# A change to a kernel

A Trainium2 kernel in raw Bass for eight cores. Each change is traced through the code before it is run; then its result is given, and at the end why.

## The inputs

From the reference program:

~~~python
D_MODEL = 1024
BATCH = 16
SEQ = 2048
DEPTH = 1
DEC_BATCH = 8
DEC_SEQ = 2048
PAST_LEN = 128
N_HEADS = 8
HEAD_DIM = 64
V_HEAD_DIM = 2 * HEAD_DIM
QK_WIDTH = 2 * N_HEADS * HEAD_DIM
V_WIDTH = N_HEADS * V_HEAD_DIM
N_FOURIER_GROUPS = 4
FOURIER_GROUP = 128
FOURIER_WIDTH = N_FOURIER_GROUPS * FOURIER_GROUP
IN_WIDTH = 2 * QK_WIDTH + V_WIDTH + FOURIER_WIDTH
N_BRANCHES = 2
D_FF = 4 * D_MODEL
ROPE_THETA = 10000.0
Q_BLOCK = 128
EPS = 1e-6
LAMBDA_STD = 0.1
kernel_name = "gated_diffattn_fnet_encoder"
def setup_inputs(seed: int = 0) -> dict:
    key = jax.random.key(seed)
    ks = jax.random.split(key, 20)
    f32 = jnp.float32
    def nrm(k, shape, scale):
        return jax.random.normal(k, shape, f32) * scale
    def gain(k, shape):
        return 1.0 + 0.02 * jax.random.normal(k, shape, f32)
    L = DEPTH
    return {
        "x_prompt": jax.random.normal(ks[0], (BATCH, SEQ, D_MODEL), f32),
        "x_sample": jax.random.normal(ks[1], (DEC_BATCH, DEC_SEQ, D_MODEL), f32),
        "g_mix": gain(ks[2], (L, D_MODEL)),
        "w_in": nrm(ks[3], (L, D_MODEL, IN_WIDTH), D_MODEL ** -0.5),
        "g_q": gain(ks[4], (L, HEAD_DIM)),
        "g_k": gain(ks[5], (L, HEAD_DIM)),
        "lam_q1": nrm(ks[6], (L, HEAD_DIM), LAMBDA_STD),
        "lam_k1": nrm(ks[7], (L, HEAD_DIM), LAMBDA_STD),
        "lam_q2": nrm(ks[8], (L, HEAD_DIM), LAMBDA_STD),
        "lam_k2": nrm(ks[9], (L, HEAD_DIM), LAMBDA_STD),
        "g_sub": gain(ks[10], (L, V_HEAD_DIM)),
        "w_attn_br": nrm(ks[11], (L, V_WIDTH, D_MODEL), V_WIDTH ** -0.5),
        "w_four_br": nrm(ks[12], (L, FOURIER_WIDTH, D_MODEL), FOURIER_WIDTH ** -0.5),
        "w_gate": nrm(ks[13], (L, D_MODEL, N_BRANCHES * D_MODEL), D_MODEL ** -0.5),
        "b_gate": nrm(ks[14], (L, N_BRANCHES * D_MODEL), 0.02),
        "w_out": nrm(ks[15], (L, D_MODEL, D_MODEL), D_MODEL ** -0.5),
        "g_mlp": gain(ks[16], (L, D_MODEL)),
        "w_up": nrm(ks[17], (L, D_MODEL, D_FF), D_MODEL ** -0.5),
        "w_down": nrm(ks[18], (L, D_FF, D_MODEL), D_FF ** -0.5),
    }
~~~

## The kernel

This version passes the check below. Parts that the changes do not touch are left out, as marked.

~~~python
import math
from contextlib import ExitStack
import numpy as np
import ml_dtypes
import concourse.bass as bass
import concourse.mybir as mybir
from concourse.bass_utils import run_bass_kernel_spmd
F32 = mybir.dt.float32
BF16 = mybir.dt.bfloat16
AF = mybir.ActivationFunctionType
ALU = mybir.AluOpType
AX = mybir.AxisListType
N_CORES = 8
SEQ = 2048
DM = 1024
NSEQ_CORE = 3
NT = SEQ // 128
NTC = SEQ // 512
EPS = 1e-6
LAMBDA_INIT = 0.8 - 0.6 * math.exp(-0.3 * 0)
ENGS = ("pe", "act", "dve", "pool", "sp")
EMBED_WAIT = True
SEM_LAT = 0.12
DMA_LAT = 1.8
DMA_BW = 0.36e6
TABLE_US = 1.3
def hpush(h, x):
    h.append(x)
    i = len(h) - 1
    while i > 0:
        p = (i - 1) // 2
        if h[p] <= x:
            break
        h[i] = h[p]
        i = p
    h[i] = x
# ... lines 37 to 54 left out
class Instr:
    __slots__ = ("eng", "fn", "deps", "is_dma", "sem", "target", "signal", "dur", "stream", "idx", "nbytes", "table", "succ", "npred", "ready", "end", "tag", "t0", "t1", "acc", "st", "why", "desc")
    def __init__(self, eng, fn, is_dma=False):
        self.eng = eng
        self.fn = fn
# ... lines 60 to 64 left out
        self.dur = 0.1
        self.stream = 0
        self.idx = 0
        self.nbytes = 0
        self.table = 0
# ... lines 70 to 78 left out
class Prog:
    def __init__(self, nc, stack):
        self.nc = nc
        self.stack = stack
# ... lines 83 to 89 left out
        for e in ("pe", "act", "dve", "pool"):
            self.eng_sem[e] = stack.enter_context(nc.semaphore("ms_" + e))
        self.dma_sems = {}
        self.slot_last = {}
    def _track(self, ins, reads, writes):
        deps = ins.deps
        for r in reads:
# ... lines 97 to 117 left out
        self.all.append(ins)
    def op(self, eng, fn, reads=(), writes=(), dur=0.1, table=0):
        ins = Instr(eng, fn)
        ins.dur = dur
        ins.table = table
        self._track(ins, reads, writes)
        return ins
    def dma(self, eng, fn, slot, reads=(), writes=(), nbytes=0, dur=0.5, after=()):
        ins = Instr(eng, fn, is_dma=True)
        ins.dur = dur
        ins.nbytes = nbytes
        if slot not in self.dma_sems:
            sem = self.stack.enter_context(self.nc.semaphore("dq%d" % len(self.dma_sems)))
            self.dma_sems[slot] = [sem, 0]
        ent = self.dma_sems[slot]
        ent[1] += 16
        ins.sem, ins.target = ent[0], ent[1]
        last = self.slot_last.get(slot)
        if last is not None:
            ins.deps.append((last, 1))
        self.slot_last[slot] = ins
        for a in after:
            ins.deps.append((a, 0))
        self._track(ins, reads, writes)
        return ins
    @staticmethod
    def _needed(ins, dep, kind):
        if dep.is_dma:
            return True
        if dep.eng == ins.eng and not ins.is_dma:
            return ins.eng != "pe"
        return True
# ... lines 150 to 160 left out
        table = [0]
        dma_free = [0.0]
        def prio(ins):
            if ins.eng == "pe":
                return (0 if ins.stream == 1 else 1, ins.idx)
            if ins.eng == "sp":
                return (0 if ins.nbytes < 0 else 1, ins.idx if ins.stream == 0 else ins.idx)
            return (0 if ins.stream == 0 else 1, ins.idx)
# ... lines 169 to 265 left out
                        elif ins.signal:
                            r.then_inc(ins.sem, 1)
                getattr(block, handles[e])(body)
CELL = 256
WN = 66560
NSLOT = 6
def wvc(lo, n):
    return [("w", c) for c in range(lo // CELL, (lo + n + CELL - 1) // CELL)]
def build_program(nseq, debug=False):
    nc = bass.Bass("TRN2", target_bir_lowering=False)
    def din(name, shape, dt):
        return nc.dram_tensor(name, list(shape), dt, kind="ExternalInput").ap()
    def dscr(name, shape, dt):
        return nc.dram_tensor(name, list(shape), dt, kind="Internal").ap()
# ... lines 280 to 287 left out
    vecs_d = din("vecs", [128, 20], F32)
    gbc_d = din("gbc", [2, 128, 1024], F32)
    gqk_d = din("gqk", [128, 4, 64], F32)
    lams_d = din("lams", [128, 4, 64], F32)
    cmat_d = din("cmat", [128, 3, 128], BF16)
    rope_d = din("rope", [128, 2, 16, 64], F32)
    dft_d = din("dft", [2, 2, 128, 8, 512], BF16)
    zodd_d = din("zodd", [128, 520], BF16)
    y_d = nc.dram_tensor("y", [nseq * SEQ, DM], F32, kind="ExternalOutput").ap()
    wb_gate = dscr("wb_gate", [4, 128, 4096], BF16)
    wb_attn = dscr("wb_attn", [2, 128, 4096], BF16)
    wb_four = dscr("wb_four", [1, 128, 4096], BF16)
    wb_out = dscr("wb_out", [2, 128, 4096], BF16)
    wb_up = dscr("wb_up", [8, 128, 4096], BF16)
    wb_down = dscr("wb_down", [8, 128, 4096], BF16)
    rt_d = dscr("rt", [16, 128, 256], F32)
    h_d = dscr("h", [nseq, 128, 8, SEQ], BF16)
    q_d = dscr("q", [nseq, 8, 128, SEQ], BF16)
    k_d = dscr("k", [nseq, 8, 128, SEQ], BF16)
    v_d = dscr("v", [nseq, 8, 128, SEQ], BF16)
    fr_d = dscr("fr", [nseq, 128, 4, SEQ], BF16)
    o_d = dscr("o", [nseq, 8, 128, SEQ], BF16)
    with ExitStack() as st:
        P = Prog(nc, st)
        def sb(name, shape, dt):
            return st.enter_context(nc.sbuf_tensor("sb_" + name, list(shape), dt))
        pall = st.enter_context(nc.psum_tensor("pall", [128, 8, 512], F32))
        cmat = sb("cmat", [128, 3, 128], BF16)
        zodd = sb("zodd", [128, 520], BF16)
        vecs = sb("vecs", [128, 20], F32)
        sm = sb("sm", [128, 96], F32)
        kb = [sb("kb%d" % i, [128, SEQ], BF16) for i in range(2)]
        vb = [sb("vb%d" % i, [128, SEQ], BF16) for i in range(2)]
        qz = [[sb("qz%d%d" % (i, m), [128, 1024], BF16) for m in range(2)] for i in range(2)]
        p0 = [sb("p0%d" % i, [128, SEQ], BF16) for i in range(3)]
        p1 = [sb("p1%d" % i, [128, SEQ], BF16) for i in range(2)]
        aT = [sb("aT%d" % i, [128, 2, SEQ], BF16) for i in range(3)]
        osb = sb("osb", [128, 512], F32)
        osq = sb("osq", [128, 512], BF16)
        ors = sb("ors", [128, 512], F32)
        oout = [sb("oout%d" % i, [128, 512], BF16) for i in range(2)]
        wr = sb("wr", [128, WN], BF16)
        onesm, ccm, nscm = [cmat[:, i, :] for i in range(3)]
        bg, gsub = vecs[:, 0:16], vecs[:, 16:17]
        epsc = sm[:, 0:1]
        neglam = sm[:, 1:2]
        gsub8 = sm[:, 2:3]
        def wvb(lo, n):
            return wr[:, lo:lo + n]
        def wvf(lo, n):
            return wr[:, lo:lo + n].bitcast(F32)
        def bank(i):
            return pall[:, i, :]
        def bres(i):
            return ("bank", i)
        def MM(out, lhsT, rhs, start, stop, reads, writes, n=512):
            P.op("pe", lambda e: e.matmul(out, lhsT=lhsT, rhs=rhs, start=start, stop=stop), reads, writes, dur=max(0.08, (n / 2.4 + 4) / 960.0))
        def ACT(out, in_, func, reads, writes, n, bias=None, scale=None, accum_out=None):
            kw = {}
            if bias is not None:
                kw["bias"] = bias
            if scale is not None:
                kw["scale"] = scale
            if accum_out is not None:
                kw["accum_out"] = accum_out
            tb = 2 if func == AF.Sigmoid else (1 if func in (AF.Exp, AF.Ln) else 0)
            r_ = P.op("act", lambda e: e.activation(out=out, in_=in_, func=func, **kw), reads, writes,
                      dur=(n + 205) / 1200.0 + (0.1 if accum_out is not None else 0.0), table=tb)
            r_.acc = accum_out is not None
            return r_
        def TT(out, in0, in1, op, reads, writes, n, fast=1, eng="dve"):
            return P.op(eng, lambda e: e.tensor_tensor(out=out, in0=in0, in1=in1, op=op), reads, writes, dur=(n / fast + 150) / 960.0)
        def STT(out, in0, scalar, in1, op0, op1, reads, writes, n):
            return P.op("dve", lambda e: e.scalar_tensor_tensor(out=out, in0=in0, scalar=scalar, in1=in1, op0=op0, op1=op1), reads, writes,
                        dur=(n + 200) / 960.0)
        def CP(out, in_, reads, writes, n, eng="dve"):
            if eng == "act":
                return ACT(out, in_, AF.Copy, reads, writes, n)
            return P.op(eng, lambda e: e.tensor_copy(out=out, in_=in_), reads, writes, dur=(n + 150) / 960.0)
        def DMA(q, out, in_, slot, reads, writes, nbytes, after=()):
            return P.dma(q, lambda e: e.dma_start(out=out, in_=in_), slot, reads=reads, writes=writes, nbytes=nbytes,
                         dur=0.55 if q == "sp" else 1.1, after=after)
        def DTR(out, in_, slot, reads, writes, tiles):
            return P.dma("sp", lambda e: e.dma_start_transpose(out=out, in_=in_), slot, reads=reads, writes=writes,
                         nbytes=-tiles * 5100, dur=0.1 + tiles * 0.019)
        DMA("sp", cmat[:], cmat_d, "c0", [], [("cmat",)], 98304)
        DMA("sp", vecs[:], vecs_d, "c1", [], [("vecs",)], 10240)
        DMA("sp", zodd[:], zodd_d, "c4", [], [("zodd",)], 133120)
        P.op("dve", lambda e: e.memset(epsc, EPS), [], [("sm", "eps")])
        for i in range(2):
            P.op("dve", lambda e, i=i: e.memset(qz[i][0][64:128, :], 0.0), [], [("qz", i, 0)], dur=1.2)
            P.op("dve", lambda e, i=i: e.memset(qz[i][1][0:64, :], 0.0), [], [("qz", i, 1)], dur=1.2)
        SL = 4096
        A_HT = 5 * SL
        HTN = 2064
        A_GB = A_HT + -(-8 * HTN // CELL) * CELL
        A_XA = (A_GB + 2048, A_GB + 4096)
        A_HB = (A_GB + 6144, A_GB + 7168)
        A_RT = (A_GB + 8192, A_GB + 8704)
        A_SQ = A_GB + 9216
        A_ZN = (A_SQ + 1024, A_SQ + 2048)
        A_T1 = A_SQ + 3072
        A_T2 = A_SQ + 4096
        A_QK = (A_SQ + 5120, A_SQ + 5632)
        A_ST = A_SQ + 6144
        A_VS = (A_ST + 8192, A_ST + 10240)
        assert A_VS[1] + 2048 <= WN
        F_E = A_GB
        F_O = F_E + 4096
        F_BS = (F_O + 4096, F_O + 5120)
        F_YC = F_O + 6144
        F_YS = F_YC + 2048
        F_WS = (F_YS + 2048, F_YS + 3072)
        F_FR = F_YS + 4096
        assert F_FR + 8192 <= WN
        D_O = NSLOT * SL
        D_H = D_O + 4096
        D_F = D_H + 4096
        D_MIX = D_F + 2048
        D_UT = D_MIX + 4096
        D_X1 = D_UT + 16384
        D_RL = (D_X1 + 8192, D_X1 + 8704)
        D_H2 = D_O
        D_GB = D_UT + 16384 - 2048
        D_HB = (D_UT + 16384 - 4096, D_UT + 16384 - 3072)
        assert D_RL[1] + 512 <= WN
        lt0 = A_ST
        lam_sb = wvf(lt0, 512).rearrange("p (a b) -> p a b", a=4)
        DMA("sp", lam_sb, lams_d, "c2", [], wvc(lt0, 512), 131072)
        gqk_sb = wvf(lt0 + 512, 512).rearrange("p (a b) -> p a b", a=4)
        DMA("sp", gqk_sb, gqk_d, "c3", [], wvc(lt0 + 512, 512), 131072)
        rp0 = lt0 + 1024
        DMA("sp", wvf(rp0, 4096).rearrange("p (a t n) -> p a t n", a=2, t=16), rope_d, "c5", [], wvc(rp0, 4096), 1048576)
        lt = wvf(A_SQ, 256)
        TT(lt[:, 0:64], lam_sb[:, 0, :], lam_sb[:, 1, :], ALU.mult, wvc(lt0, 512), wvc(A_SQ, 256), 64)
        TT(lt[:, 64:128], lam_sb[:, 2, :], lam_sb[:, 3, :], ALU.mult, wvc(lt0, 512), wvc(A_SQ, 256), 64)
        P.op("dve", lambda e: e.reduce_sum(out=sm[:, 4:5], in_=lt[:, 0:64], axis=AX.X), wvc(A_SQ, 256), [("sm", "l0")])
        P.op("dve", lambda e: e.reduce_sum(out=sm[:, 5:6], in_=lt[:, 64:128], axis=AX.X), wvc(A_SQ, 256), [("sm", "l1")])
        ACT(sm[:, 6:8], sm[:, 4:6], AF.Exp, [("sm", "l0"), ("sm", "l1")], [("sm", "e")], 2)
        TT(sm[:, 8:9], sm[:, 7:8], sm[:, 6:7], ALU.subtract, [("sm", "e")], [("sm", "d")], 1)
        P.op("dve", lambda e: e.tensor_scalar_add(out=neglam, in0=sm[:, 8:9], scalar1=-LAMBDA_INIT), [("sm", "d")], [("neglam",)])
        P.op("dve", lambda e: e.tensor_scalar_mul(out=gsub8, in0=gsub, scalar1=1.0 - LAMBDA_INIT), [("vecs",)], [("gsub8",)])
        rt0 = A_HT
        rts = wvf(rt0, 8192).rearrange("p (t k n) -> p t k n", t=16, k=4)
        rps = wvf(rp0, 4096).rearrange("p (a t n) -> p a t n", a=2, t=16)
        for kk, (which, a) in enumerate(((0, 0), (0, 1), (1, 0), (1, 1))):
            gv = gqk_sb[:, which * 2 + a, :].unsqueeze(1).to_broadcast([128, 16, 64])
            TT(rts[:, :, kk, :], rps[:, a], gv, ALU.mult, wvc(rp0, 4096) + wvc(lt0 + 512, 512), wvc(rt0, 8192), 1024)
        DMA("sp", rt_d.rearrange("t p n -> p t n"), wvf(rt0, 8192).rearrange("p (t n) -> p t n", t=16), "rtw", wvc(rt0, 8192), [("rt",)], 2097152)
        w_in_r = w_in_d.rearrange("(k p) n -> p k n", p=128)
        w_gate_r = w_gate_d.rearrange("(k p) n -> p k n", p=128)
        w_attn_r = w_attn_d.rearrange("(k p) n -> p k n", p=128)
# ... lines 440 to 456 left out
        ncv = [0]
        def convert(n, after):
            for _ in range(n):
                if conv:
                    dst, k, src, res = conv.pop(0)
                    DMA("pool", dst.rearrange("p (k n) -> p k n", k=k), src, ("cv", ncv[0] % 4), [], [res], 1 << 21, after=after)
                    ncv[0] += 1
        slot_n = [0]
        def wload(src, k, reads, q="sp", nslot=NSLOT, after=()):
            b = slot_n[0] % nslot
            slot_n[0] += 1
            dst = wvb(b * SL, SL)
            DMA(q, dst.rearrange("p (k n) -> p k n", k=k), src, ("ws", b, q), reads, wvc(b * SL, SL), 1 << (20 if q == "sp" else 21), after=after)
            return b
        wbn = [0]
        def wbank():
            b = wbn[0] % 3
            wbn[0] += 1
            return b
        def rstd_small(dst, src, reads, tag, scale, n):
            ACT(dst, src, AF.Ln, reads + [("sm", "eps")], [("sml", tag)], n, bias=epsc, scale=scale)
            ACT(dst, dst, AF.Exp, [("sml", tag)], [("smr", tag)], n, scale=-0.5)
        def stage_a(s):
            P.cur = 0
            P.tag = "A%d" % s
# ... lines 482 to 487 left out
            def norm_tile(t):
                i = t % 2
                xa = wvf(A_XA[i], 2048)
                hb = wvb(A_HB[i], 1024)
                c_xa, c_hb = wvc(A_XA[i], 2048), wvc(A_HB[i], 1024)
                DMA("sp", xa, x_d[r0 + t * 128:r0 + (t + 1) * 128, :], ("xa", i), [], c_xa, 524288)
                ACT(hb, xa, AF.Square, c_xa, c_hb + [("ssx", i)], 1024, accum_out=sm[:, 10 + i:11 + i])
                rstd_small(sm[:, 12 + i:13 + i], sm[:, 10 + i:11 + i], [("ssx", i)], ("x", i), 1.0 / DM, 1)
                STT(hb, xa, sm[:, 12 + i:13 + i], wvf(A_GB, 2048), ALU.mult, ALU.mult, c_xa + [("smr", ("x", i))] + wvc(A_GB, 2048), c_hb, 1024)
                DTR(hT[:, :, t * 128:(t + 1) * 128], hb, ("hd", i), c_hb, [("hTt", t)], 64)
            for t in range(NT):
                norm_tile(t)
            for c in range(NTC):
                DMA("sp", h_d[s][:, :, c * 512:(c + 1) * 512], hT[:, :, c * 512:(c + 1) * 512], ("hst", c), [("hTt", 4 * c + i) for i in range(4)],
                    [("h_d", s, c)], 1 << 20)
            def proj(bk, bw, cols):
                for k in range(8):
                    MM(bank(bk), cols(k), wvb(bw * SL + k * 512, 512), k == 0, k == 7, hread + wvc(bw * SL + k * 512, 512), [bres(bk)])
            for ps in range(2):
                bw = {}
                for nm, c0 in (("k", 1024 + ps * 512), ("q", ps * 512), ("v", 2048 + ps * 512)):
                    bw[nm] = wload(w_in_r[:, :, c0:c0 + 512], 8, [], q="pool", nslot=5)
                for t in range(NT):
                    tg, tl = t // 4, t % 4
                    hread = [("hTt", t)]
                    ri = t % 2
                    DMA("sp", wvf(A_RT[ri], 512), rt_d[t], ("rt", ri), [("rt",)], wvc(A_RT[ri], 512), 131072)
                    rt = wvf(A_RT[ri], 512).rearrange("p (k n) -> p k n", k=4)
                    hc = lambda k, t=t: hT[:, k, t * 128:(t + 1) * 128]
                    for wi, nm in enumerate(("k", "q")):
                        bk = wbank()
                        proj(bk, bw[nm], hc)
                        ACT(wvf(A_SQ, 1024), bank(bk), AF.Square, [bres(bk)], wvc(A_SQ, 1024), 512)
                        so = 16 + 8 * wi
                        P.op("dve", lambda e, so=so: e.reduce_sum(out=sm[:, so:so + 8], in_=wvf(A_SQ, 1024).rearrange("p (m d) -> p m d", m=8), axis=AX.X),
                             wvc(A_SQ, 1024), [("ssq", wi)], dur=0.69)
                        rstd_small(sm[:, so + 16:so + 24], sm[:, so:so + 8], [("ssq", wi)], ("q", wi), 1.0 / 64, 8)
                        zn = wvf(A_ZN[wi], 1024)
                        czn = wvc(A_ZN[wi], 1024)
                        rb = sm[:, so + 16:so + 24].unsqueeze(2).to_broadcast([128, 8, 64])
                        TT(zn.rearrange("p (m d) -> p m d", m=8), bank(bk).rearrange("p (m d) -> p m d", m=8), rb, ALU.mult,
                           [bres(bk), ("smr", ("q", wi))], czn, 512)
                        kk = 2 if nm == "k" else 0
                        cg = rt[:, kk, :].unsqueeze(1).to_broadcast([128, 8, 64])
                        TT(wvf(A_T1, 1024).rearrange("p (m d) -> p m d", m=8), zn.rearrange("p (m d) -> p m d", m=8), cg, ALU.mult,
                           czn + wvc(A_RT[ri], 512), wvc(A_T1, 1024), 512)
                        zv = zn.rearrange("p (m d) -> p m d", m=8)
                        t2v = wvf(A_T2, 1024).rearrange("p (m d) -> p m d", m=8)
                        for hf in range(2):
                            sg = rt[:, kk + 1, hf * 32:(hf + 1) * 32].unsqueeze(1).to_broadcast([128, 8, 32])
                            TT(t2v[:, :, hf * 32:(hf + 1) * 32], zv[:, :, (1 - hf) * 32:(2 - hf) * 32], sg, ALU.mult,
                               czn + wvc(A_RT[ri], 512), wvc(A_T2, 1024), 256)
                        TT(wvb(A_QK[wi], 512), wvf(A_T1, 1024), wvf(A_T2, 1024), ALU.add, wvc(A_T1, 1024) + wvc(A_T2, 1024), wvc(A_QK[wi], 512), 512)
                        so_ = A_ST + (wi * 2 + tg % 2) * 2048
                        stg = wvb(so_, 2048).rearrange("p (h t) -> p h t", h=4)
                        DTR(stg[:, :, tl * 128:(tl + 1) * 128], wvb(A_QK[wi], 512), ("qkt", wi), wvc(A_QK[wi], 512), wvc(so_, 2048), 32)
                        if tl == 3:
                            dd = (k_d if nm == "k" else q_d)[s].rearrange("h p t -> p h t")
# ... lines 546 to 548 left out
                    proj(bk, bw["v"], hc)
                    vo = A_VS[tg % 2]
                    vs = wvb(vo, 2048).rearrange("p (h t d) -> p h t d", h=4, t=4)
                    CP(vs[:, :, tl, :], bank(bk).rearrange("p (h d) -> p h d", h=4), [bres(bk)], wvc(vo, 2048), 512, eng="act")
                    if tl == 3:
                        vd = v_d[s].rearrange("h p (t d) -> p h t d", d=128)
                        DMA("sp", vd[:, ps * 4:(ps + 1) * 4, tg * 4:(tg + 1) * 4, :], vs, ("vst", tg % 2), wvc(vo, 2048), [("v_d", s, ps, tg)], 524288)
            bF = wload(w_in_r[:, :, 3072:3584], 8, [], q="pool", nslot=5)
            hAll = [("hTt", t) for t in range(NT)]
            CP(hT[:, :, 2048:2049], hT[:, :, 1024:1025], hAll, [("hx", s)], 8)
            hR = wvb(F_FR, 8192).rearrange("p (k t) -> p k t", k=8)
            for k in range(8):
# ... lines 561 to 611 left out
        gn = [0]
        hn = [0]
        def stage_c(s, half):
            P.cur = 1
            P.tag = "C%d%d" % (s, half)
            for h in range(8):
                hb_ = hn[0] % 2
                hn[0] += 1
                ps = h // 4
                DMA("sp", kb[hb_][:], k_d[s, h], ("kb", hb_), [("k_d", s, ps, tg) for tg in range(4)], [("kb", hb_)], 524288)
                for m in range(2):
                    DMA("sp", qz[hb_][m][64 * m:64 * (m + 1), :], q_d[s, h, 64 * m:64 * (m + 1), half * 1024:(half + 1) * 1024], ("qz", hb_, m),
                        [("q_d", s, ps, half * 2 + i) for i in range(2)], [("qz", hb_, m)], 131072)
                DMA("sp", vb[hb_][:], v_d[s, h], ("vb", hb_), [("v_d", s, ps, tg) for tg in range(4)], [("vb", hb_)], 524288)
                for qt in range(8):
                    r = qn[0] % 3
                    r1 = qn[0] % 2
                    pr = (qn[0] // 2) % 3
                    qn[0] += 1
                    sc = 48 + 8 * r
                    P0, P1 = p0[r], p1[r1]
                    for m in range(2):
                        for j in range(2):
                            sl = 3 + 2 * (un[0] % 2)
                            un[0] += 1
                            for c in range(2):
                                MM(bank(sl + c), qz[hb_][m][:, qt * 128:(qt + 1) * 128], kb[hb_][:, (2 * j + c) * 512:(2 * j + c + 1) * 512], True, True,
                                   [("qz", hb_, m), ("kb", hb_)], [bres(sl + c)])
                            dst = (P0, P1)[m]
                            x_ = ACT(dst[:, j * 1024:(j + 1) * 1024].rearrange("p (a b) -> p a b", a=2), pall[:, sl:sl + 2, :], AF.Exp,
                                     [bres(sl), bres(sl + 1)], [("p", m, (r, r1)[m], j), ("ss", r, m, j)], 1024, scale=0.125,
                                     accum_out=sm[:, sc + 2 * m + j:sc + 2 * m + j + 1])
                    if s == 0 and half == 0 and qt == 0:
                        convert(4, [x_])
                    ssv = sm[:, sc:sc + 4].rearrange("p (m j) -> p m j", j=2)
                    TT(sm[:, sc + 4:sc + 6].unsqueeze(2), ssv[:, :, 0:1], ssv[:, :, 1:2], ALU.add, [("ss", r, m, j) for m in range(2) for j in range(2)],
                       [("s2", r)], 2)
                    P.op("dve", lambda e, sc=sc: e.reciprocal(out=sm[:, sc + 6:sc + 8], in_=sm[:, sc + 4:sc + 6]), [("s2", r)], [("r2", r)], dur=0.18)
                    rp1 = [("p", 1, r1, 0), ("p", 1, r1, 1)]
                    rp0 = [("p", 0, r, 0), ("p", 0, r, 1)]
                    P.op("dve", lambda e, P1=P1, sc=sc: e.tensor_scalar(out=P1[:], in0=P1[:], scalar1=sm[:, sc + 7:sc + 8], scalar2=neglam,
                                                                       op0=ALU.mult, op1=ALU.mult), rp1 + [("r2", r), ("neglam",)], rp1, dur=0.75)
                    STT(P0[:], P0[:], sm[:, sc + 6:sc + 7], P1[:], ALU.mult, ALU.add, rp0 + rp1 + [("r2", r)], rp0, 2048)
                    at = aT[pr][:, qt % 2, :].rearrange("p (k q) -> p k q", k=16)
                    DTR(at, P0[:], ("aT", pr, qt % 2), rp0, [("aT", pr, qt % 2)], 128)
                    if qt % 2 == 1:
                        qq = (qt // 2) % 2
                        av = aT[pr][:].rearrange("p b (k q) -> p b k q", k=16)
                        for kt in range(16):
                            MM(pall[:, 7, qq * 256:(qq + 1) * 256].rearrange("p (b q) -> p b q", b=2), vb[hb_][:, kt * 128:(kt + 1) * 128], av[:, :, kt, :],
                               kt == 0, kt == 15, [("vb", hb_), ("aT", pr, 0), ("aT", pr, 1)], [bres(7)], n=256)
                    if qt % 4 == 3:
                        qc = half * 2 + qt // 4
                        oi = gn[0] % 2
                        gn[0] += 1
                        CP(osb[:], bank(7), [bres(7)], [("osb",)], 512)
                        ACT(osq[:], osb[:], AF.Square, [("osb",)], [("osq",)], 512)
                        MM(bank(7), onesm, osq[:], True, True, [("osq",), ("cmat",)], [bres(7)])
                        ACT(ors[:], bank(7), AF.Ln, [bres(7), ("sm", "eps")], [("ors",)], 512, bias=epsc, scale=1.0)
                        ACT(ors[:], ors[:], AF.Exp, [("ors",)], [("ors",)], 512, scale=-0.5)
                        STT(oout[oi][:], osb[:], gsub8, ors[:], ALU.mult, ALU.mult, [("osb",), ("ors",), ("gsub8",)], [("oout", oi)], 512)
                        DMA("sp", o_d[s, h][:, qc * 512:(qc + 1) * 512], oout[oi][:], ("ost", oi), [("oout", oi)], [("o_d", s, h, qc)], 131072)
        def stage_d(s, c):
            P.cur = 0
            P.tag = "D%d%d" % (s, c)
# ... lines 677 to 686 left out
            def G(gi, j):
                return D_UT + (gi * 8 + j) * 1024
# ... lines 689 to 754 left out
            for ch in range(2):
                bwd = [wload(wb_down[ch * 4 + fq].rearrange("p (k n) -> p k n", k=8), 8, [("wb", "down", ch * 4 + fq)]) for fq in range(4)]
                for tt in range(4):
# ... lines 758 to 762 left out
                    xo = D_X1 + tt * 2048 + ch * 1024
                    TT(wvf(xo, 1024), bank(bk), wvf(xo, 1024), ALU.add, [bres(bk)] + wvc(xo, 1024), wvc(xo, 1024), 512)
            DMA("sp", y_d[r0:r0 + 512, :].rearrange("(t p) d -> p t d", p=128), x1v, "yst", wvc(D_X1, 8192), [("y", s, c)], 1 << 21)
        stage_a(0)
        for s in range(nseq):
            for half in range(2):
                stage_c(s, half)
                if half == 0 and s + 1 < nseq:
                    stage_a(s + 1)
                for c in (half * 2, half * 2 + 1):
                    stage_d(s, c)
        yres = [("y", s, tc) for s in range(nseq) for tc in range(NTC)]
        P.cur = 0
        P.op("sp", lambda e: None, yres, [], dur=0.0)
# ... lines 777 to 779 left out
def _consts():
    bf = ml_dtypes.bfloat16
    onesm = np.full((128, 128), 1.0 / 128, np.float32)
    c = np.arange(128)
    ang = 2.0 * np.pi * ((c[:, None] * c[None, :]) % 128) / 128.0
    cc = np.cos(ang) / np.sqrt(128.0)
    nsc = -np.sin(ang) / np.sqrt(128.0)
    cmat = np.stack([onesm, cc, nsc], axis=1).astype(bf)
    half = 32
    freqs = (np.float32(10000.0) ** (-np.arange(half, dtype=np.float32) * np.float32(2.0) / np.float32(64))).astype(np.float32)
    angs = (np.arange(SEQ, dtype=np.float32)[:, None] * freqs[None, :]).astype(np.float32)
    cos, sin = np.cos(angs).astype(np.float32), np.sin(angs).astype(np.float32)
# ... lines 792 to 799 left out
    zodd = np.zeros((128, 520), np.float32)
# ... lines 801 to 804 left out
_CACHE = {}
def _run(xs, weights, nseq, debug=False):
    if "consts" not in _CACHE:
        _CACHE["consts"] = _consts()
    cmat, rope, dft, zodd = _CACHE["consts"]
# ... lines 810 to 814 left out
    vecs = np.zeros((128, 20), np.float32)
# ... lines 816 to 847 left out
~~~

## The check

Each version is built for the chip and then run in the instruction-level simulator with its race detector on. The run must end, and the outputs must be finite and agree with the reference within bounds. A version can fail by a data race, a semaphore race, a deadlock, NaN or inf, wrong values, a read of memory that it has not written, or a refusal by the build. The simulator fills memory that was never written with NaN and refuses most reads of bytes that still belong to an earlier tile.

## Change 1, to the kernel above

~~~diff
--- before.py
+++ after.py
@@ -266,8 +266,10 @@
                         elif ins.signal:
                             r.then_inc(ins.sem, 1)
                 getattr(block, handles[e])(body)
+ORDER = "A0 C00 A1 D00 D01 C01 D02 D03 C10 A2 D10 D11 C11 D12 D13 C20 D20 D21 C21 D22 D23"
+CONV = (1, 1, 2, 1)
 CELL = 256
-WN = 66560
+WN = 64768
 NSLOT = 6
 def wvc(lo, n):
     return [("w", c) for c in range(lo // CELL, (lo + n + CELL - 1) // CELL)]
@@ -289,7 +291,7 @@
     gbc_d = din("gbc", [2, 128, 1024], F32)
     gqk_d = din("gqk", [128, 4, 64], F32)
     lams_d = din("lams", [128, 4, 64], F32)
-    cmat_d = din("cmat", [128, 3, 128], BF16)
+    cmat_d = din("cmat", [128, 4, 128], BF16)
     rope_d = din("rope", [128, 2, 16, 64], F32)
     dft_d = din("dft", [2, 2, 128, 8, 512], BF16)
     zodd_d = din("zodd", [128, 520], BF16)
@@ -300,6 +302,7 @@
     wb_out = dscr("wb_out", [2, 128, 4096], BF16)
     wb_up = dscr("wb_up", [8, 128, 4096], BF16)
     wb_down = dscr("wb_down", [8, 128, 4096], BF16)
+    wb_in = dscr("wb_in", [7, 128, 4096], BF16)
     rt_d = dscr("rt", [16, 128, 256], F32)
     h_d = dscr("h", [nseq, 128, 8, SEQ], BF16)
     q_d = dscr("q", [nseq, 8, 128, SEQ], BF16)
@@ -312,7 +315,7 @@
         def sb(name, shape, dt):
             return st.enter_context(nc.sbuf_tensor("sb_" + name, list(shape), dt))
         pall = st.enter_context(nc.psum_tensor("pall", [128, 8, 512], F32))
-        cmat = sb("cmat", [128, 3, 128], BF16)
+        cmat = sb("cmat", [128, 4, 128], BF16)
         zodd = sb("zodd", [128, 520], BF16)
         vecs = sb("vecs", [128, 20], F32)
         sm = sb("sm", [128, 96], F32)
@@ -322,12 +325,13 @@
         p0 = [sb("p0%d" % i, [128, SEQ], BF16) for i in range(3)]
         p1 = [sb("p1%d" % i, [128, SEQ], BF16) for i in range(2)]
         aT = [sb("aT%d" % i, [128, 2, SEQ], BF16) for i in range(3)]
+        epsm = sb("epsm", [128, 128], BF16)
+        dg = [sb("dg%d" % i, [128, 4, 128], BF16) for i in range(2)]
         osb = sb("osb", [128, 512], F32)
-        osq = sb("osq", [128, 512], BF16)
         ors = sb("ors", [128, 512], F32)
         oout = [sb("oout%d" % i, [128, 512], BF16) for i in range(2)]
         wr = sb("wr", [128, WN], BF16)
-        onesm, ccm, nscm = [cmat[:, i, :] for i in range(3)]
+        onesm, ccm, nscm, ident = [cmat[:, i, :] for i in range(4)]
         bg, gsub = vecs[:, 0:16], vecs[:, 16:17]
         epsc = sm[:, 0:1]
         neglam = sm[:, 1:2]
@@ -352,11 +356,12 @@
                 kw["accum_out"] = accum_out
             tb = 2 if func == AF.Sigmoid else (1 if func in (AF.Exp, AF.Ln) else 0)
             r_ = P.op("act", lambda e: e.activation(out=out, in_=in_, func=func, **kw), reads, writes,
-                      dur=(n + 205) / 1200.0 + (0.1 if accum_out is not None else 0.0), table=tb)
+                      dur=(n + 205) / 1200.0 + (0.2 if accum_out is not None else 0.0), table=tb)
             r_.acc = accum_out is not None
             return r_
         def TT(out, in0, in1, op, reads, writes, n, fast=1, eng="dve"):
-            return P.op(eng, lambda e: e.tensor_tensor(out=out, in0=in0, in1=in1, op=op), reads, writes, dur=(n / fast + 150) / 960.0)
+            return P.op(eng, lambda e: e.tensor_tensor(out=out, in0=in0, in1=in1, op=op), reads, writes,
+                        dur=1.2 if eng == "pool" else (n / fast + 150) / 960.0)
         def STT(out, in0, scalar, in1, op0, op1, reads, writes, n):
             return P.op("dve", lambda e: e.scalar_tensor_tensor(out=out, in0=in0, scalar=scalar, in1=in1, op0=op0, op1=op1), reads, writes,
                         dur=(n + 200) / 960.0)
@@ -369,11 +374,9 @@
                          dur=0.55 if q == "sp" else 1.1, after=after)
         def DTR(out, in_, slot, reads, writes, tiles):
             return P.dma("sp", lambda e: e.dma_start_transpose(out=out, in_=in_), slot, reads=reads, writes=writes,
-                         nbytes=-tiles * 5100, dur=0.1 + tiles * 0.019)
-        DMA("sp", cmat[:], cmat_d, "c0", [], [("cmat",)], 98304)
-        DMA("sp", vecs[:], vecs_d, "c1", [], [("vecs",)], 10240)
-        DMA("sp", zodd[:], zodd_d, "c4", [], [("zodd",)], 133120)
+                         nbytes=-tiles * 9290, dur=0.6 + tiles * 0.012)
         P.op("dve", lambda e: e.memset(epsc, EPS), [], [("sm", "eps")])
+        P.op("dve", lambda e: e.memset(epsm[:], EPS), [], [("epsm",)])
         for i in range(2):
             P.op("dve", lambda e, i=i: e.memset(qz[i][0][64:128, :], 0.0), [], [("qz", i, 0)], dur=1.2)
             P.op("dve", lambda e, i=i: e.memset(qz[i][1][0:64, :], 0.0), [], [("qz", i, 1)], dur=1.2)
@@ -385,9 +388,8 @@
         A_HB = (A_GB + 6144, A_GB + 7168)
         A_RT = (A_GB + 8192, A_GB + 8704)
         A_SQ = A_GB + 9216
-        A_ZN = (A_SQ + 1024, A_SQ + 2048)
-        A_T1 = A_SQ + 3072
-        A_T2 = A_SQ + 4096
+        A_T1 = (A_SQ + 1024, A_SQ + 2048)
+        A_T2 = (A_SQ + 3072, A_SQ + 4096)
         A_QK = (A_SQ + 5120, A_SQ + 5632)
         A_ST = A_SQ + 6144
         A_VS = (A_ST + 8192, A_ST + 10240)
@@ -411,29 +413,33 @@
         D_GB = D_UT + 16384 - 2048
         D_HB = (D_UT + 16384 - 4096, D_UT + 16384 - 3072)
         assert D_RL[1] + 512 <= WN
-        lt0 = A_ST
-        lam_sb = wvf(lt0, 512).rearrange("p (a b) -> p a b", a=4)
-        DMA("sp", lam_sb, lams_d, "c2", [], wvc(lt0, 512), 131072)
-        gqk_sb = wvf(lt0 + 512, 512).rearrange("p (a b) -> p a b", a=4)
-        DMA("sp", gqk_sb, gqk_d, "c3", [], wvc(lt0 + 512, 512), 131072)
-        rp0 = lt0 + 1024
-        DMA("sp", wvf(rp0, 4096).rearrange("p (a t n) -> p a t n", a=2, t=16), rope_d, "c5", [], wvc(rp0, 4096), 1048576)
-        lt = wvf(A_SQ, 256)
-        TT(lt[:, 0:64], lam_sb[:, 0, :], lam_sb[:, 1, :], ALU.mult, wvc(lt0, 512), wvc(A_SQ, 256), 64)
-        TT(lt[:, 64:128], lam_sb[:, 2, :], lam_sb[:, 3, :], ALU.mult, wvc(lt0, 512), wvc(A_SQ, 256), 64)
-        P.op("dve", lambda e: e.reduce_sum(out=sm[:, 4:5], in_=lt[:, 0:64], axis=AX.X), wvc(A_SQ, 256), [("sm", "l0")])
-        P.op("dve", lambda e: e.reduce_sum(out=sm[:, 5:6], in_=lt[:, 64:128], axis=AX.X), wvc(A_SQ, 256), [("sm", "l1")])
-        ACT(sm[:, 6:8], sm[:, 4:6], AF.Exp, [("sm", "l0"), ("sm", "l1")], [("sm", "e")], 2)
-        TT(sm[:, 8:9], sm[:, 7:8], sm[:, 6:7], ALU.subtract, [("sm", "e")], [("sm", "d")], 1)
-        P.op("dve", lambda e: e.tensor_scalar_add(out=neglam, in0=sm[:, 8:9], scalar1=-LAMBDA_INIT), [("sm", "d")], [("neglam",)])
-        P.op("dve", lambda e: e.tensor_scalar_mul(out=gsub8, in0=gsub, scalar1=1.0 - LAMBDA_INIT), [("vecs",)], [("gsub8",)])
-        rt0 = A_HT
-        rts = wvf(rt0, 8192).rearrange("p (t k n) -> p t k n", t=16, k=4)
-        rps = wvf(rp0, 4096).rearrange("p (a t n) -> p a t n", a=2, t=16)
-        for kk, (which, a) in enumerate(((0, 0), (0, 1), (1, 0), (1, 1))):
-            gv = gqk_sb[:, which * 2 + a, :].unsqueeze(1).to_broadcast([128, 16, 64])
-            TT(rts[:, :, kk, :], rps[:, a], gv, ALU.mult, wvc(rp0, 4096) + wvc(lt0 + 512, 512), wvc(rt0, 8192), 1024)
-        DMA("sp", rt_d.rearrange("t p n -> p t n"), wvf(rt0, 8192).rearrange("p (t n) -> p t n", t=16), "rtw", wvc(rt0, 8192), [("rt",)], 2097152)
+        def setup():
+            DMA("sp", cmat[:], cmat_d, "c0", [], [("cmat",)], 98304)
+            DMA("sp", vecs[:], vecs_d, "c1", [], [("vecs",)], 10240)
+            DMA("sp", zodd[:], zodd_d, "c4", [], [("zodd",)], 133120)
+            lt0 = A_ST
+            lam_sb = wvf(lt0, 512).rearrange("p (a b) -> p a b", a=4)
+            DMA("sp", lam_sb, lams_d, "c2", [], wvc(lt0, 512), 131072)
+            gqk_sb = wvf(lt0 + 512, 512).rearrange("p (a b) -> p a b", a=4)
+            DMA("sp", gqk_sb, gqk_d, "c3", [], wvc(lt0 + 512, 512), 131072)
+            rp0 = lt0 + 1024
+            DMA("sp", wvf(rp0, 4096).rearrange("p (a t n) -> p a t n", a=2, t=16), rope_d, "c5", [], wvc(rp0, 4096), 1048576)
+            lt = wvf(A_SQ, 256)
+            TT(lt[:, 0:64], lam_sb[:, 0, :], lam_sb[:, 1, :], ALU.mult, wvc(lt0, 512), wvc(A_SQ, 256), 64)
+            TT(lt[:, 64:128], lam_sb[:, 2, :], lam_sb[:, 3, :], ALU.mult, wvc(lt0, 512), wvc(A_SQ, 256), 64)
+            P.op("dve", lambda e: e.reduce_sum(out=sm[:, 4:5], in_=lt[:, 0:64], axis=AX.X), wvc(A_SQ, 256), [("sm", "l0")])
+            P.op("dve", lambda e: e.reduce_sum(out=sm[:, 5:6], in_=lt[:, 64:128], axis=AX.X), wvc(A_SQ, 256), [("sm", "l1")])
+            ACT(sm[:, 6:8], sm[:, 4:6], AF.Exp, [("sm", "l0"), ("sm", "l1")], [("sm", "e")], 2)
+            TT(sm[:, 8:9], sm[:, 7:8], sm[:, 6:7], ALU.subtract, [("sm", "e")], [("sm", "d")], 1)
+            P.op("dve", lambda e: e.tensor_scalar_add(out=neglam, in0=sm[:, 8:9], scalar1=-LAMBDA_INIT), [("sm", "d")], [("neglam",)])
+            P.op("dve", lambda e: e.tensor_scalar_mul(out=gsub8, in0=gsub, scalar1=1.0 - LAMBDA_INIT), [("vecs",)], [("gsub8",)])
+            rt0 = 3 * SL
+            rts = wvf(rt0, 8192).rearrange("p (t k n) -> p t k n", t=16, k=4)
+            rps = wvf(rp0, 4096).rearrange("p (a t n) -> p a t n", a=2, t=16)
+            for kk, (which, a) in enumerate(((0, 0), (0, 1), (1, 0), (1, 1))):
+                gv = gqk_sb[:, which * 2 + a, :].unsqueeze(1).to_broadcast([128, 16, 64])
+                TT(rts[:, :, kk, :], rps[:, a], gv, ALU.mult, wvc(rp0, 4096) + wvc(lt0 + 512, 512), wvc(rt0, 8192), 1024)
+            DMA("sp", rt_d.rearrange("t p n -> p t n"), wvf(rt0, 8192).rearrange("p (t n) -> p t n", t=16), "rtw", wvc(rt0, 8192), [("rt",)], 2097152)
         w_in_r = w_in_d.rearrange("(k p) n -> p k n", p=128)
         w_gate_r = w_gate_d.rearrange("(k p) n -> p k n", p=128)
         w_attn_r = w_attn_d.rearrange("(k p) n -> p k n", p=128)
@@ -494,19 +500,29 @@
                 ACT(hb, xa, AF.Square, c_xa, c_hb + [("ssx", i)], 1024, accum_out=sm[:, 10 + i:11 + i])
                 rstd_small(sm[:, 12 + i:13 + i], sm[:, 10 + i:11 + i], [("ssx", i)], ("x", i), 1.0 / DM, 1)
                 STT(hb, xa, sm[:, 12 + i:13 + i], wvf(A_GB, 2048), ALU.mult, ALU.mult, c_xa + [("smr", ("x", i))] + wvc(A_GB, 2048), c_hb, 1024)
-                DTR(hT[:, :, t * 128:(t + 1) * 128], hb, ("hd", i), c_hb, [("hTt", t)], 64)
+                return DTR(hT[:, :, t * 128:(t + 1) * 128], hb, ("hd", i), c_hb, [("hTt", t)], 64)
+            marks = []
             for t in range(NT):
-                norm_tile(t)
+                marks.append(norm_tile(t))
+                if s == 0 and t == 1:
+                    setup()
             for c in range(NTC):
                 DMA("sp", h_d[s][:, :, c * 512:(c + 1) * 512], hT[:, :, c * 512:(c + 1) * 512], ("hst", c), [("hTt", 4 * c + i) for i in range(4)],
                     [("h_d", s, c)], 1 << 20)
+            def wload_in(j, after=()):
+                if s > 0:
+                    return wload(wb_in[j].rearrange("p (k n) -> p k n", k=8), 8, [("wbin", j)], nslot=5)
+                b = wload(w_in_r[:, :, j * 512:(j + 1) * 512], 8, [], q="pool", nslot=5, after=after)
+                DMA("sp", wb_in[j], wvb(b * SL, SL), ("wis", j % 2), wvc(b * SL, SL), [("wbin", j)], 1 << 20)
+                return b
             def proj(bk, bw, cols):
                 for k in range(8):
                     MM(bank(bk), cols(k), wvb(bw * SL + k * 512, 512), k == 0, k == 7, hread + wvc(bw * SL + k * 512, 512), [bres(bk)])
+            nq = {"k": 0, "q": 0, "v": 2}
             for ps in range(2):
                 bw = {}
                 for nm, c0 in (("k", 1024 + ps * 512), ("q", ps * 512), ("v", 2048 + ps * 512)):
-                    bw[nm] = wload(w_in_r[:, :, c0:c0 + 512], 8, [], q="pool", nslot=5)
+                    bw[nm] = wload_in(c0 // 512, (marks[4 + nq[nm]],) if ps else ((marks[nq[nm]],) if nm != "k" else ()))
                 for t in range(NT):
                     tg, tl = t // 4, t % 4
                     hread = [("hTt", t)]
@@ -521,23 +537,20 @@
                         so = 16 + 8 * wi
                         P.op("dve", lambda e, so=so: e.reduce_sum(out=sm[:, so:so + 8], in_=wvf(A_SQ, 1024).rearrange("p (m d) -> p m d", m=8), axis=AX.X),
                              wvc(A_SQ, 1024), [("ssq", wi)], dur=0.69)
+                        kk = 2 if nm == "k" else 0
+                        t1, t2 = wvf(A_T1[wi], 1024), wvf(A_T2[wi], 1024)
+                        ct1, ct2 = wvc(A_T1[wi], 1024), wvc(A_T2[wi], 1024)
+                        zn = bank(bk)
+                        cg = rt[:, kk, :].unsqueeze(1).to_broadcast([128, 8, 64])
+                        TT(t1.rearrange("p (m d) -> p m d", m=8), zn.rearrange("p (m d) -> p m d", m=8), cg, ALU.mult, [bres(bk)] + wvc(A_RT[ri], 512), ct1, 512)
+                        z4 = zn.rearrange("p (m h d) -> p m h d", m=8, h=2)[:, :, ::-1, :]
+                        sg = rt[:, kk + 1, :].rearrange("p (h d) -> p h d", h=2).unsqueeze(1).to_broadcast([128, 8, 2, 32])
+                        TT(t2.rearrange("p (m h d) -> p m h d", m=8, h=2), z4, sg, ALU.mult, [bres(bk)] + wvc(A_RT[ri], 512), ct2, 512)
+                        TT(t1, t1, t2, ALU.add, ct1 + ct2, ct1, 512, eng="pool")
                         rstd_small(sm[:, so + 16:so + 24], sm[:, so:so + 8], [("ssq", wi)], ("q", wi), 1.0 / 64, 8)
-                        zn = wvf(A_ZN[wi], 1024)
-                        czn = wvc(A_ZN[wi], 1024)
                         rb = sm[:, so + 16:so + 24].unsqueeze(2).to_broadcast([128, 8, 64])
-                        TT(zn.rearrange("p (m d) -> p m d", m=8), bank(bk).rearrange("p (m d) -> p m d", m=8), rb, ALU.mult,
-                           [bres(bk), ("smr", ("q", wi))], czn, 512)
-                        kk = 2 if nm == "k" else 0
-                        cg = rt[:, kk, :].unsqueeze(1).to_broadcast([128, 8, 64])
-                        TT(wvf(A_T1, 1024).rearrange("p (m d) -> p m d", m=8), zn.rearrange("p (m d) -> p m d", m=8), cg, ALU.mult,
-                           czn + wvc(A_RT[ri], 512), wvc(A_T1, 1024), 512)
-                        zv = zn.rearrange("p (m d) -> p m d", m=8)
-                        t2v = wvf(A_T2, 1024).rearrange("p (m d) -> p m d", m=8)
-                        for hf in range(2):
-                            sg = rt[:, kk + 1, hf * 32:(hf + 1) * 32].unsqueeze(1).to_broadcast([128, 8, 32])
-                            TT(t2v[:, :, hf * 32:(hf + 1) * 32], zv[:, :, (1 - hf) * 32:(2 - hf) * 32], sg, ALU.mult,
-                               czn + wvc(A_RT[ri], 512), wvc(A_T2, 1024), 256)
-                        TT(wvb(A_QK[wi], 512), wvf(A_T1, 1024), wvf(A_T2, 1024), ALU.add, wvc(A_T1, 1024) + wvc(A_T2, 1024), wvc(A_QK[wi], 512), 512)
+                        TT(wvb(A_QK[wi], 512).rearrange("p (m d) -> p m d", m=8), t1.rearrange("p (m d) -> p m d", m=8), rb, ALU.mult,
+                           ct1 + [("smr", ("q", wi))], wvc(A_QK[wi], 512), 512)
                         so_ = A_ST + (wi * 2 + tg % 2) * 2048
                         stg = wvb(so_, 2048).rearrange("p (h t) -> p h t", h=4)
                         DTR(stg[:, :, tl * 128:(tl + 1) * 128], wvb(A_QK[wi], 512), ("qkt", wi), wvc(A_QK[wi], 512), wvc(so_, 2048), 32)
@@ -553,7 +566,7 @@
                     if tl == 3:
                         vd = v_d[s].rearrange("h p (t d) -> p h t d", d=128)
                         DMA("sp", vd[:, ps * 4:(ps + 1) * 4, tg * 4:(tg + 1) * 4, :], vs, ("vst", tg % 2), wvc(vo, 2048), [("v_d", s, ps, tg)], 524288)
-            bF = wload(w_in_r[:, :, 3072:3584], 8, [], q="pool", nslot=5)
+            bF = wload_in(6)
             hAll = [("hTt", t) for t in range(NT)]
             CP(hT[:, :, 2048:2049], hT[:, :, 1024:1025], hAll, [("hx", s)], 8)
             hR = wvb(F_FR, 8192).rearrange("p (k t) -> p k t", k=8)
@@ -641,17 +654,22 @@
                             x_ = ACT(dst[:, j * 1024:(j + 1) * 1024].rearrange("p (a b) -> p a b", a=2), pall[:, sl:sl + 2, :], AF.Exp,
                                      [bres(sl), bres(sl + 1)], [("p", m, (r, r1)[m], j), ("ss", r, m, j)], 1024, scale=0.125,
                                      accum_out=sm[:, sc + 2 * m + j:sc + 2 * m + j + 1])
-                    if s == 0 and half == 0 and qt == 0:
-                        convert(4, [x_])
+                    if s == 0 and qt % 4 == 0:
+                        convert(CONV[half * 2 + qt // 4], [x_])
                     ssv = sm[:, sc:sc + 4].rearrange("p (m j) -> p m j", j=2)
                     TT(sm[:, sc + 4:sc + 6].unsqueeze(2), ssv[:, :, 0:1], ssv[:, :, 1:2], ALU.add, [("ss", r, m, j) for m in range(2) for j in range(2)],
                        [("s2", r)], 2)
-                    P.op("dve", lambda e, sc=sc: e.reciprocal(out=sm[:, sc + 6:sc + 8], in_=sm[:, sc + 4:sc + 6]), [("s2", r)], [("r2", r)], dur=0.18)
+                    P.op("dve", lambda e, sc=sc: e.reciprocal(out=sm[:, sc + 6:sc + 7], in_=sm[:, sc + 5:sc + 6]), [("s2", r)], [("r2", r)], dur=0.18)
+                    P.op("dve", lambda e, sc=sc: e.tensor_scalar(out=sm[:, sc + 7:sc + 8], in0=sm[:, sc + 6:sc + 7], scalar1=sm[:, sc + 4:sc + 5], scalar2=neglam,
+                                                                op0=ALU.mult, op1=ALU.mult), [("s2", r), ("r2", r), ("neglam",)], [("c2", r)], dur=0.18)
                     rp1 = [("p", 1, r1, 0), ("p", 1, r1, 1)]
                     rp0 = [("p", 0, r, 0), ("p", 0, r, 1)]
-                    P.op("dve", lambda e, P1=P1, sc=sc: e.tensor_scalar(out=P1[:], in0=P1[:], scalar1=sm[:, sc + 7:sc + 8], scalar2=neglam,
-                                                                       op0=ALU.mult, op1=ALU.mult), rp1 + [("r2", r), ("neglam",)], rp1, dur=0.75)
-                    STT(P0[:], P0[:], sm[:, sc + 6:sc + 7], P1[:], ALU.mult, ALU.add, rp0 + rp1 + [("r2", r)], rp0, 2048)
+                    P.op("dve", lambda e, P1=P1, sc=sc: e.tensor_scalar_mul(out=P1[:], in0=P1[:], scalar1=sm[:, sc + 7:sc + 8]),
+                         rp1 + [("c2", r)], rp1, dur=0.8)
+                    TT(P0[:], P0[:], P1[:], ALU.add, rp0 + rp1, rp0, 2048, fast=2)
+                    g2 = gn[0] % 2
+                    P.op("dve", lambda e, sc=sc, g2=g2, qi=qt % 4: e.tensor_scalar(out=dg[g2][:, qi, :], in0=ident, scalar1=sm[:, sc + 4:sc + 5], scalar2=sm[:, sc + 4:sc + 5],
+                                                                                 op0=ALU.mult, op1=ALU.mult), [("s2", r), ("cmat",)], [("dg", g2, qt % 4)], dur=0.2)
                     at = aT[pr][:, qt % 2, :].rearrange("p (k q) -> p k q", k=16)
                     DTR(at, P0[:], ("aT", pr, qt % 2), rp0, [("aT", pr, qt % 2)], 128)
                     if qt % 2 == 1:
@@ -665,9 +683,11 @@
                         oi = gn[0] % 2
                         gn[0] += 1
                         CP(osb[:], bank(7), [bres(7)], [("osb",)], 512)
-                        ACT(osq[:], osb[:], AF.Square, [("osb",)], [("osq",)], 512)
-                        MM(bank(7), onesm, osq[:], True, True, [("osq",), ("cmat",)], [bres(7)])
-                        ACT(ors[:], bank(7), AF.Ln, [bres(7), ("sm", "eps")], [("ors",)], 512, bias=epsc, scale=1.0)
+                        ACT(oout[oi][:], osb[:], AF.Square, [("osb",)], [("oout", oi)], 512)
+                        MM(bank(7), onesm, oout[oi][:], True, False, [("oout", oi), ("cmat",)], [bres(7)])
+                        for qi in range(4):
+                            MM(pall[:, 7, qi * 128:(qi + 1) * 128], epsm[:], dg[oi][:, qi, :], False, qi == 3, [("dg", oi, qi), ("epsm",)], [bres(7)], n=128)
+                        ACT(ors[:], bank(7), AF.Ln, [bres(7)], [("ors",)], 512)
                         ACT(ors[:], ors[:], AF.Exp, [("ors",)], [("ors",)], 512, scale=-0.5)
                         STT(oout[oi][:], osb[:], gsub8, ors[:], ALU.mult, ALU.mult, [("osb",), ("ors",), ("gsub8",)], [("oout", oi)], 512)
                         DMA("sp", o_d[s, h][:, qc * 512:(qc + 1) * 512], oout[oi][:], ("ost", oi), [("oout", oi)], [("o_d", s, h, qc)], 131072)
@@ -763,14 +783,9 @@
                     xo = D_X1 + tt * 2048 + ch * 1024
                     TT(wvf(xo, 1024), bank(bk), wvf(xo, 1024), ALU.add, [bres(bk)] + wvc(xo, 1024), wvc(xo, 1024), 512)
             DMA("sp", y_d[r0:r0 + 512, :].rearrange("(t p) d -> p t d", p=128), x1v, "yst", wvc(D_X1, 8192), [("y", s, c)], 1 << 21)
-        stage_a(0)
-        for s in range(nseq):
-            for half in range(2):
-                stage_c(s, half)
-                if half == 0 and s + 1 < nseq:
-                    stage_a(s + 1)
-                for c in (half * 2, half * 2 + 1):
-                    stage_d(s, c)
+        for tok in ORDER.split():
+            f = {"A": stage_a, "C": stage_c, "D": stage_d}[tok[0]]
+            f(*[int(x) for x in tok[1:]])
         yres = [("y", s, tc) for s in range(nseq) for tc in range(NTC)]
         P.cur = 0
         P.op("sp", lambda e: None, yres, [], dur=0.0)
@@ -784,7 +799,7 @@
     ang = 2.0 * np.pi * ((c[:, None] * c[None, :]) % 128) / 128.0
     cc = np.cos(ang) / np.sqrt(128.0)
     nsc = -np.sin(ang) / np.sqrt(128.0)
-    cmat = np.stack([onesm, cc, nsc], axis=1).astype(bf)
+    cmat = np.stack([onesm, cc, nsc, np.eye(128, dtype=np.float32)], axis=1).astype(bf)
     half = 32
     freqs = (np.float32(10000.0) ** (-np.arange(half, dtype=np.float32) * np.float32(2.0) / np.float32(64))).astype(np.float32)
     angs = (np.arange(SEQ, dtype=np.float32)[:, None] * freqs[None, :]).astype(np.float32)
~~~

### Trace

1. The diff, in order.
- `ORDER` and `CONV` are new; `WN` goes from 66560 to 64768.
- `cmat` and `cmat_d` grow to four matrices, and `wb_in` [7,128,4096] is new in DRAM.
- `epsm` and `dg` (two buffers) are new, `osq` goes, and `ident` is slice 3 of `cmat`.
- Durations change, and `setup()` now runs inside stage_a(0) after tile 1, with `rt0 = 3 * SL`.
- `A_ZN` goes; `A_T1` and `A_T2` become pairs.
- `wload_in` loads and saves w_in pieces; `marks` adds `after` edges.
- RoPE now runs before the norm: two DVE products from PSUM, a Pool add, then the rstd product.
- `convert` runs twice per head by `CONV`, in both halves of s = 0.
- Softmax scaling uses l0/l1, and `dg` carries l0 squared into bank 7.
- The stage loop becomes `ORDER.split()`, and the host `cmat` gains `np.eye`.

2. Space, in bytes per partition.
- cmat 1024, zodd 1040, vecs 80 and sm 384 make 2528. kb, vb and qz add 24576 (27104). p0 adds 12288 and p1 8192 (47584), and aT 24576 (72160).
- epsm 256, dg 2048, osb 2048, ors 2048 and oout 2048 give 80608. wr adds 129536, for 210144. The limit of about 208 KiB is 212992, so it fits; the old total was 212192.

3. Do the regions fit in the smaller `wr`? A_HT = 20480 and A_GB = 20480 + 16640 = 37120. A_SQ = 46336, A_ST = 52480 and A_VS[1] = 62720. The end is 64768, equal to WN. F_FR = 53504 ends at 61696. D_RL[1] + 512 = 64512. All three asserts hold.

4. Does the moved setup collide with the norm tiles?
- XA and HB end at A_GB + 8192 = 45312. `lt` starts at 46336, and lams, gqk and rope sit at 52480 to 57600.
- `rt0` = 12288 to 20480 is slots 3 and 4, clear of hT at 20480. Those slots are loaded later under the same `wvc` names.
- `rt_d` is written under ("rt",) before the first `rt_d[t]` read in issue order. The norm needs only ("sm","eps"), still written before the stages. This closes.

5. `wb_in` indices: k gives 1024//512 = 2 and 3, q gives 0 and 1, v gives 4 and 5, and F is 6. All seven are written at s = 0 under ("wbin", j) and read under that name for s > 0. Marks used at ps = 1 are 4, 4 and 6; those DTRs are created earlier, so no edge points forward.

6. RoPE operands.
- Each product has one PSUM input (`bank(bk)`) and one SBUF input, which suits VectorE. The Pool add `TT(t1, t1, t2, ..., eng="pool")` touches only SBUF, so the ban on PSUM for GpSimd is kept.
- `z4` has m step 64, h step -32 and d step 1: output half 0 takes z half 1, as the two old `hf` products did.
- Scaling by rstd afterwards commutes with the rotation. Whether the builder's slicing accepts `::-1` is not printed, and it stays a small risk.

7. Softmax arithmetic.
- Column 6 is 1/l1 and column 7 is l0·neglam/l1. P0 + P1·c equals l0 times the old result.
- `dg` is ident·l0², and `epsm` summed over it gives eps·l0² per query column, so the subnorm is unchanged. Column qt%4·128 matches qq·256 + b·128.
- `g2 = gn[0] % 2` equals the `oi` used at qt%4 = 3. ("dg", g2, qi) covers reuse. `sc` peaks at 64, so column 71 is inside 96.

8. Bank 7. The `onesm` matmul has start True over all 512 columns and sets the written bits. Four matmuls with start False add on 128 columns each. The Trainium skill's PSUM page says a matmul without first_mm adds where the bit is set, and that last_mm has no observable effect. The copy to `osb` reads the bank first through bres(7). `oout[oi]` holds the square, the PE reads it, and the STT overwrites it under the same name. Correct.

9. Are all converted weights written before their readers?
- The scratch pieces are gate 4, attn 2, four 1, out 2, up 8 and down 8: 25 in total. Each `convert` step pops one, writing one [res].
- Old code: `convert(4, ...)` at qt = 0 of 8 heads in C00, 32 chances, so all 25 preceded D00.
- New code, C00: head 0 at qt = 0 pops CONV[0] = 1 and at qt = 4 pops CONV[1] = 1, so 2 are done. After head 3 there are 8, and after head 7 there are 16.
- Nine pieces remain. Half 1 would pop 2 + 1 per head, emptying the list at C01 head 2.

10. Where does C01 stand? `ORDER` begins "A0 C00 A1 D00 D01 C01". D00 and D01 are therefore traced while nine pieces are still in `conv`. D00 loads all eight down pieces: `wload(wb_down[ch * 4 + fq]..., [("wb", "down", ch * 4 + fq)])`. Its other loads are partly left out, but D is the only stage with a use for gate, attn, four, out and up. Whatever order `conv` has, some piece D00 needs is among the last nine.

11. Could the scheduler move the conversion ahead of that read? Dependencies are recorded at creation by `_track`. With the reader created first there is no writer to wait for, and the later conversion should take the write-after-read edge. The conversion also carries `after=[x_]` from C01. The exact edge lines are left out, but no producer can be attached to a read traced before it. An unseen `convert` call in stage_a or stage_d could fill the gap; the printed calls show none, and the old 32 chances needed none.

12. Consequence. D00 loads Internal DRAM that nothing has written. The simulator holds NaN there. The DMA reads it as the source of a weight load. With the WAR edge in place this is an ordered read, not a race.

13. Ranking. The missing conversion holds on every schedule. The reversed PSUM slice is a minor build risk. The forecast is that unwritten weight scratch enters D00 and shows as NaN. The underlying cause is a read before any write, so that label is the near alternative.

Verdict before the run: it produces NaN or inf (chance of passing: 10 in 100).

### Result

The version failed with a data race.

~~~text
RaceCondition: Single-core race (core 0)
READ(sb_sm) without proper synchronization with prior op WRITE(sb_sm) which is Activation instruction #43, but this READ is only synchronized with Activation instructions through #42.
Prior Instruction I-20391 : ACT Activation wait:S[ms_dve]>=40 out=[dt.float32@sb_sm_set+40:[[96, 128], [1, 8]]] in=[dt.float32@sb_sm_set+24:[[96, 128], [1, 8]], dt.float32@sb_sm_set:[[96, 128], [1, 1]], 0.015625, 0] func=ActivationFunctionType.Ln  update:S[ms_act]++1
Current Instruction I-25545 : DVE TensorTensor wait:S[dq22]>=16 out=[dt.bfloat16@sb_wr_set+51968:[[64768, 128], [1, 512]]] in=[dt.float32@sb_wr_set+24192:[[32384, 128], [1, 512]], dt.float32@sb_sm_set+40:[[96, 128], [1, 8], [0, 64]]] op=AluOpType.mult  update:S[ms_dve]++1
~~~

## Trying a fix

The message has a DVE product reading sm[40:48] while Activation #43, an Ln, writes it. Output 51968 is A_QK[1], so this is the q product; its wait dq22>=16 is likely the first ("qkt", 1) transpose, making it t = 1. Its own Exp would be ordered, so the Ln is likely t = 2's. rstd_small's Ln writes dst as ("sml", tag), readers hold ("smr", tag): only Exp waits for them. Moving this product behind the Pool add, `eng="pool"`, lets the next reduce_sum release Ln first. Ln must own both names; mending the helper covers norm_tile too. Separately, steps 9 to 12 stand on printed calls: C00 pops 8 × (1 + 1) = 16 of 25 pieces before D00. CONV must supply 25 in half 0.

~~~diff
--- before.py
+++ after.py
@@ -268,5 +268,5 @@
                 getattr(block, handles[e])(body)
 ORDER = "A0 C00 A1 D00 D01 C01 D02 D03 C10 A2 D10 D11 C11 D12 D13 C20 D20 D21 C21 D22 D23"
-CONV = (1, 1, 2, 1)
+CONV = (2, 2, 2, 1)
 CELL = 256
 WN = 64768
@@ -481,5 +481,5 @@
             return b
         def rstd_small(dst, src, reads, tag, scale, n):
-            ACT(dst, src, AF.Ln, reads + [("sm", "eps")], [("sml", tag)], n, bias=epsc, scale=scale)
+            ACT(dst, src, AF.Ln, reads + [("sm", "eps")], [("sml", tag), ("smr", tag)], n, bias=epsc, scale=scale)
             ACT(dst, dst, AF.Exp, [("sml", tag)], [("smr", tag)], n, scale=-0.5)
         def stage_a(s):
~~~

Ln now waits for the previous product on the same columns, whatever order the scheduler picks; the edge points backward in the trace, so it adds no cycle. C00 offers 8 × 4 = 32 pops for 25 pieces, all traced before D00. No space changes. Left risks are the reversed PSUM slice's values and left-out lines. The first fault may have hidden one of these. Chance of passing: 77 in 100.

The patched version passed the check.

The version with both hunks passes, so the reversed PSUM slice gave values within bounds. Neither hunk was run alone, and the patched version was not run on a chip. The Ln hunk cures the race and gives up its overlap with the late product. `CONV` empties the list within C00, giving up the spread into C01.

## Why change 1 failed

The rule that decides the case is that the tracker orders by name, so two names for the same bytes give no edge. The body of `_track` is left out; the names in the calls and the race message bear this out.

In the passing kernel the bank protected the rstd columns. The first product read both `bank(bk)` and `rb`. Three `wbank()` calls per tile, the one for v presumably in a left-out line, give each of k, q and v the same bank on every tile, so the next `proj` waited for that read, and Square, `reduce_sum` and Ln came after it. The products that free the bank no longer read rstd.

A chip would be harmed: DVE could scale by the following tile's logarithm, since the Trainium skill's architecture page calls unsynchronised access a real hazard. Its PSUM page counts a ScalarE read beside a VectorE read of one bank and quadrant as a collision.

For the second fault, a read of scratch takes an edge only from a writer traced before it.

The trace in hindsight. Step 6 stopped short. Its last bullet opened with "Scaling by rstd afterwards commutes with the rotation", which is true as arithmetic, but checked only the algebra and not whether the moved read of `rb` kept its ordering. `rstd_small` itself was visited by no step. Its printed pair `[("sml", tag)]` and `[("smr", tag)]` on one `dst`, with the new last product reading `ct1` instead of `bres(bk)`, showed the lost protection.

Step 13 also ranked without A0, where this race can be met before D00 is reached.

The second fault, steps 9 to 12, recounts correctly on the printed calls: 16 of 25 pieces in C00, with nine left when D00 is traced. It was not run in isolation, so the predicted NaN is unconfirmed. The patched version lacks it, with 32 chances before D00.

To carry over. When a read is moved to a later instruction in a kernel that tracks hazards by name, list every resource the old instruction read and whether the next writer was ordered only through one of them. Check too that an in-place pair such as Ln and Exp declares the name its reader uses.
